# A change to a kernel

A Trainium2 kernel in raw Bass. Each change is traced through the code before it is run; then its result is given, and at the end why.

## The inputs

From the reference program:

~~~python
D_MODEL = 1024
BATCH = 1
SEQ = 512
DEPTH = 1
DEC_BATCH = 8
DEC_SEQ = 1
PAST_LEN = 4096
PAGE_SIZE = 128
MIX_WIDTH = D_MODEL
GM_WIDTH = MIX_WIDTH // 2
CV_WIDTH = MIX_WIDTH - GM_WIDTH
GM_HEADS = 4
GM_HEAD_DIM = GM_WIDTH // GM_HEADS
CHUNK = 128
CV_GROUPS = 4
CONV_WIDTH = 31
IN_COLS = 2 * GM_WIDTH + 2 * CV_WIDTH
N_MEM = 256
XA_HEADS = 4
XA_HEAD_DIM = D_MODEL // XA_HEADS
N_GROUPS = 4
EXPERTS_PER_GROUP = 8
TOP_K_IN_GROUP = 2
EXPERT_FF = D_MODEL // 4
EPS = 1e-6
kernel_name = "hymba_gmlp_conformer_memxattn_hmoe_step"
~~~

The reference program's inputs, by name, type and shape:

~~~text
x_prompt: float32 [1, 512, 1024]
x_sample: float32 [8, 1, 1024]
mem_prompt: float32 [1, 256, 1024]
cache_conv: float32 [1, 8, 30, 512]
cache_mem_k: float32 [1, 8, 256, 4, 256]
cache_mem_v: float32 [1, 8, 256, 4, 256]
norm_mix_g: float32 [1, 1024]
w_in: float32 [1, 1024, 2048]
gm_ln_g: float32 [1, 4, 128]
gm_ln_b: float32 [1, 4, 128]
gm_ws: float32 [1, 4, 128, 128]
gm_bs: float32 [1, 4, 128]
conv_w: float32 [1, 31, 512]
conv_b: float32 [1, 512]
cv_ln_g: float32 [1, 512]
cv_ln_b: float32 [1, 512]
w_out: float32 [1, 1024, 1024]
norm_mem_g: float32 [1, 1024]
norm_xa_g: float32 [1, 1024]
xa_wq: float32 [1, 1024, 1024]
xa_wk: float32 [1, 1024, 1024]
xa_wv: float32 [1, 1024, 1024]
xa_wo: float32 [1, 1024, 1024]
norm_ffn_g: float32 [1, 1024]
router_g: float32 [1, 1024, 4]
router_g_b: float32 [1, 4]
router_e: float32 [1, 1024, 4, 8]
router_e_b: float32 [1, 4, 8]
exp_w1: float32 [1, 4, 8, 1024, 256]
exp_w3: float32 [1, 4, 8, 1024, 256]
exp_w2: float32 [1, 4, 8, 256, 1024]
final_norm_g: float32 [1024]
~~~

## The kernel

This version passes the check below. Parts that the changes do not touch are left out, as marked.

~~~python
from contextlib import ExitStack
import numpy as np
import concourse.bass as bass
from concourse import mybir
F32 = mybir.dt.float32
F32R = mybir.dt.float32r
I32 = mybir.dt.int32
ALU = mybir.AluOpType
ACT = mybir.ActivationFunctionType
AX_X = mybir.AxisListType.X
P = 128
D = 1024
KT_D = D // P
SEQ = 512
NS = 8
T = SEQ + NS
HT = T // 2
R = NS * 4
TILES = [(0, P), (P, P), (2 * P, P), (3 * P, P), (SEQ, NS)]
NT = len(TILES)
GM = 512
HEADS = 4
TAPS = 31
# ... lines 24 to 28 left out
NG, NE = 4, 8
EXPERTS = NG * NE
FF = 256
EPS = 1e-6
CHUNK = 2048
SLOT_BYTES = 4 * CHUNK
RAW = 4
BAND = 32
CAP = P // 2
# ... lines 38 to 43 left out
PAIRS = len(ROUNDS)
FIXED = 28
assert ROUNDS[-1][-1] + 1 == FIXED and PAIRS % 2 == 0
OVER = 2 * T // CAP
MORE_ITEMS = EXPERTS - FIXED + OVER
COLS = PAIRS + MORE_ITEMS // 2 + 2
LIST = BAND
# ... lines 51 to 61 stand in the diff
FIRST = [P * q + n * (P // len(r)) for q, r in enumerate(ALL_ROUNDS) for n in range(len(r))]
HEAVY, MIDDLE, LIGHT = ([p for p in range(STATIC, EXPERTS) if CAPS[p] == c] for c in (P, P // 2, P // 4))
BY_RANK = HEAVY + MIDDLE + LIGHT + list(range(STATIC))
# ... lines 65 to 69 left out
    out, at = [], 0
# ... lines 71 to 80 left out
LOGIT_BAND = P // 2
W_IN_COLS = [1024, 1536, 1280, 1792, 512, 768, 0, 256]
STREAM = ([("x", 0), ("x", 1)] + [("w_in", i) for i in range(8)] + [("mem", 0)]
# ... lines 84 to 91 left out
HOME = [HOMES.get(key, c % RAW) for c, key in enumerate(STREAM)]
BEFORE = [next((b for b in range(c - 1, -1, -1) if HOME[b] == HOME[c]), None) for c in range(len(STREAM))]
AT = {key: c for c, key in enumerate(STREAM)}
# ... lines 95 to 102 left out
               ("wq", 7), ("score", 3)]
            + [("pv", i) for i in range(4)] + [("wo",) + u for u in WO_UNITS])
MM_AT = {key: m for m, key in enumerate(MM_ORDER)}
# ... lines 106 to 112 stand in the diff
            + [f"t{j}{b}" for j in range(NT) for b in range(2)])
TA_AT = {key: a for a, key in enumerate(TA_ORDER)}
# ... lines 115 to 123 left out
def trunk_kernel(nc, a, outs):
# ... lines 125 to 127 left out
    y_rows = nc.dram_tensor("y_rows", (2 * T, D), F32, kind="Internal").ap()
    with ExitStack() as ctx:
        def sem(name):
            return ctx.enter_context(nc.semaphore(name))
        base = (nc.sbuf_base + 63) // 64 * 64
# ... lines 133 to 138 left out
        def at(name, shape, dt, offset):
            return nc.alloc_sbuf_tensor_at(name, shape, dt, offset=offset)
        def sb(name, shape, dt=F32):
            return at(name, shape, dt, room(4 * int(np.prod(shape[1:]))))
# ... lines 143 to 148 left out
        ROW = 4 * T
        xh_at, xl_at, x_at, ch_at, cl_at = (room(8 * ROW) for _ in range(5))
# ... lines 151 to 165 left out
        ones = sb("ones", [P, P])
        upper = sb("upper", [P, P])
# ... lines 168 to 179 left out
        s_at = room(2048 + 4 * 4 * NS * TAPS)
# ... lines 181 to 192 left out
        ids = sb("ids", [P, COLS], I32)
        gids = sb("gids", [P, COLS], I32)
        of_slot = sb("of_slot", [P, 2, COLS])
# ... lines 196 to 198 left out
        gk = sb("gk", [P, KT_D])
# ... lines 200 to 203 left out
        tok_ss = sb("tok_ss", [P, NT])
        diag = at("diag", [P, NT, P], F32, z_at)
        band = sb("band", [P, BAND])
        two_rows = sb("two_rows", [P, NS, NS])
# ... lines 208 to 213 stand in the diff
        conv_sq = at("conv_sq", [P, 4, T], F32, ch_at + 4 * ROW)
        xs_rows = at("xs_rows", [NS, D], F32, cl_at)
# ... lines 216 to 259 left out
        both = route("both", [P, NT, EXPERTS])
        ptmp = route("ptmp", [P, NT, EXPERTS])
        wtmp = at("wtmp", [P, 2, NT, EXPERTS], F32, ch_at + 5120)
        place = route("place", [P, 2, NT])
# ... lines 264 to 267 left out
        count_to = route("count_to", [P, P])
# ... lines 269 to 274 left out
        con = route("con", [EXPERTS, 3])
# ... lines 276 to 278 left out
        less = route("less", [EXPERTS, EXPERTS])
# ... lines 280 to 283 left out
        at_rank = route("at_rank", [EXPERTS, EXPERTS])
        at_place = route("at_place", [EXPERTS, EXPERTS])
        beyond = route("beyond", [P, EXPERTS])
        first = route("first", [P, 2 * EXPERTS])
        at_own = route("at_own", [EXPERTS, EXPERTS])
        over_i = route("over_i", [EXPERTS, 2], I32)
        over_f = route("over_f", [EXPERTS, 1])
        through_of = route("through_of", [EXPERTS, EXPERTS])
        through = route("through", [P, EXPERTS])
        ends = at("ends", [P, OVER, EXPERTS], F32, s_at)
        ends_n = route("ends_n", [P, OVER])
        empty = route("empty", [P, COLS])
        w_ex = route("w_ex", [P, 3, NT])
        c_max = route("c_max", [P, 2])
        loops = route("loops", [P, 1])
        zone = [raw_at[0] + EXPERT_BYTES * i for i in range(5)]
        assert zone[3] == xh_at and zone[4] + EXPERT_BYTES <= ch_at and ch_at + SLOT_BYTES + EXPERT_BYTES <= glu_at
        e_at = [zone[0], zone[1], ch_at + SLOT_BYTES, zone[2], zone[4], zone[3]]
        w13_at = e_at + [kT_at]
        w2_at = [o + 2 * SLOT_BYTES for o in e_at] + [g1_at]
# ... lines 304 to 313 stand in the diff
        silu = at("silu", [P, FF], F32, s_at)
        gated = at("gated", [P, FF], F32, s_at + 1024)
        aT = at("aT", [P, 2, P], F32, s_at + 2048)
        yr = [at(f"yr{i}", [P, 2, D], F32, zone[0] + SLOT_BYTES * i) for i in range(NT)]
# ... lines 318 to 323 left out
        ps = [ctx.enter_context(nc.psum_tensor(f"ps{i}", [P, 2, 512], F32)) for i in range(4)]
        mm = ps[0:2]
        tv = [ps[2][:, b, :] for b in range(2)]
        ta = [ps[3][:, b, :] for b in range(2)]
# ... lines 328 to 340 left out
        tv_ready = sem("tv_ready")
        tv_used = sem("tv_used")
        ta_ready = sem("ta_ready")
        ta_used = sem("ta_used")
        own = sem("own")
# ... lines 346 to 394 left out
        x_stored = sem("x_stored")
# ... lines 396 to 398 left out
        hot_ready = sem("hot_ready")
        sum_ready = sem("sum_ready")
        rs_hot_ready = sem("rs_hot_ready")
        pass_ready = sem("pass_ready")
        gids_ready = sem("gids_ready")
        route_by_pe = sem("route_by_pe")
        route_by_dve = sem("route_by_dve")
# ... lines 406 to 413 left out
        xe_landed = [sem(f"xe_landed{i}") for i in range(ROWS)]
        xt_done = sem("xt_done")
        xa_ready = sem("xa_ready")
        xv_ready = sem("xv_ready")
        hid_ready = sem("hid_ready")
        gate_ready = sem("gate_ready")
        silu_ready = sem("silu_ready")
# ... lines 421 to 451 left out
        def raw_in(eng, key):
            c = AT[key]
            loads = sum(int(STREAM[i][0] != "x" and STREAM[i] != ("w_in", 0)) for i in range(c + 1) if HOME[i] == HOME[c])
# ... lines 455 to 470 left out
        block = ctx.enter_context(nc.Block())
        @block.sync
        def _(sp):
            def load(c):
# ... lines 475 to 481 left out
                else:
# ... lines 483 to 487 left out
                    elif was == "mem":
                        sp.wait_ge(tv_ready, TV_AT["mem3"] + 1)
# ... lines 490 to 510 left out
            first = raw[HOME[AT[("w_in", 0)]]]
            piece = CHUNK // FIRST_PARTS
            for i in range(FIRST_PARTS):
                c = slice(i * piece, (i + 1) * piece)
                k = slice(i * KT_D // FIRST_PARTS, (i + 1) * KT_D // FIRST_PARTS)
                sp.dma_start(first[:, c], a["weights"][0, :, c]).then_inc(first_in[i], 16)
# ... lines 517 to 520 left out
            for c in range(AT[("w_in", 1)], len(STREAM)):
                if c > AT[("w_in", 1)]:
                    load(c)
                if c == 4:
                    sp.dma_start(wsT[:], a["ws_turned"]).then_inc(consts_in, 16)
                    sp.dma_start(conv_s[:], a["cache_turned"]).then_inc(consts_in, 16)
                    for dst, src in ((bs_all[:], a["gm_bs"]), (ln_g[:].rearrange("p (h c) -> p h c", h=HEADS), a["gm_ln_g"]),
                                     (ln_b[:].rearrange("p (h c) -> p h c", h=HEADS), a["gm_ln_b"])):
                        sp.dma_start(dst, src[0:1].broadcast_to([P, HEADS, P])).then_inc(consts_in, 16)
# ... lines 530 to 559 left out
            def load_down(s, e):
                sp.dma_start(w2s[s][:].rearrange("p k d -> p (k d)").rearrange("p (o f) -> p o f", o=1),
                             w2[bass.ds(e, 1)].rearrange("o p f -> p o f")).then_inc(w2_in[s], 16)
# ... lines 563 to 572 left out
            sp.wait_ge(tv_ready, TV_AT["so1"] + 1)
# ... lines 574 to 579 left out
            load_down(3, 3)
            sp.wait_ge(ta_ready, len(TA_ORDER))
            load_gate_up(4, 4)
# ... lines 583 to 592 stand in the diff
            for q, places in enumerate(ROUNDS):
                coming = [p + RING for p in places if p + RING < FIXED]
                if coming:
                    which = [expert_at(p) for p in coming]
                    for h, free in enumerate((gate_ready, hid_ready)):
# ... lines 598 to 603 stand in the diff
            sp.wait_ge(route_made, 4)
            sp.wait_ge(pass_ready, 1)
            loops_n = sp.value_load(more[0:1, 0:1], min_val=1, max_val=TURNS)
# ... lines 607 to 619 left out
            sp.dma_start(fin_g[:], a["final_norm_g"].rearrange("(o d) -> o d", o=1).broadcast_to([P, D])).then_inc(fg_in, 16)
# ... lines 621 to 627 left out
            rows = y_rows.rearrange("(t k) d -> t k d", k=2)
            for t, (t0, n) in enumerate(TILES[:4]):
                sp.dma_start(yr[t][:], rows[t0:t0 + n]).then_inc(yr_in[t], 16)
# ... lines 631 to 646 left out
        def _(act):
# ... lines 648 to 650 left out
            def take(name):
                assert TA_ORDER[ta_n[0]] == name
                ta_n[0] += 1
                act.wait_ge(ta_ready, ta_n[0])
                return ta[(ta_n[0] - 1) % 2]
# ... lines 656 to 664 left out
            def root(n):
                act.wait_ge(tv_used, TV_AT[("lv1", "rs3")[n]] + 1)
# ... lines 667 to 670 left out
            first = raw[HOME[AT[("w_in", 0)]]]
            piece = CHUNK // FIRST_PARTS
            for i in range(FIRST_PARTS):
                c = slice(i * piece, (i + 1) * piece)
                act.wait_ge(first_in[i], 32)
                act.activation(w_h[0][:, c], first[:, c], ACT.Copy).then_inc(w_first_h, 1)
# ... lines 677 to 808 left out
            def values_out(h):
                m = MM_AT[("pv", h)]
                act.wait_ge(mm_ready, m + 1)
                act.activation(xH[:, 2 * h:2 * h + 2, 0:SEQ], mm[m % 2][:], ACT.Copy).then_inc(oh_ready, 1)
# ... lines 813 to 840 left out
            for b in range(2):
                act.wait_ge(tv_ready, TV_AT[f"so{b}"] + 1)
                ins = act.activation(of_samples(xH, b), own_rows(tv[TV_AT[f"so{b}"] % 2]), ACT.Copy)
            ins.then_inc(oh_ready, 1)
            act.dma_start(gk[:], a["norm_ffn_g"][0].rearrange("(p k) -> p k", k=KT_D)).then_inc(r_in, 16)
            act.dma_start(r_bias[:, 0:NG], a["router_g_b"][0:1, :].broadcast_to([P, NG])).then_inc(r_in, 16)
# ... lines 847 to 854 left out
            for b, (t0, n) in enumerate(LOGIT_HALVES):
                rows = slice(b * LOGIT_BAND, b * LOGIT_BAND + NG + EXPERTS)
                last = act.activation(lg_rows[:, t0:t0 + n], src[rows, 0:n], ACT.Copy)
            last.then_inc(ta_used, 1)
            act.wait_ge(tv_used, TV_AT["r2"] + 1)
            act.activation(rs5[:], rs5[:], ACT.Sqrt).then_inc(rs_root, 1)
            for j, (t0, n) in enumerate(TILES):
# ... lines 862 to 868 left out
                act.dma_start(x_rows[t0:t0 + n, :], x2[0:n, j, :]).then_inc(x_stored, 16)
            act.wait_ge(g_dif, 2)
            act.activation(w_ex[:, 0, :], w_ex[:, 0, :], ACT.Exp).then_inc(g_exp, 1)
            def columns_left(q, j, old=True):
                act.wait_ge(xt_done, q + 1)
                if old:
                    act.wait_ge(hid_ready, q - 1)
# ... lines 876 to 878 left out
            def silu_of(q, j, rs, old=True):
                act.wait_ge(gate_ready, q + 1)
                if old:
# ... lines 882 to 889 stand in the diff
                    columns_left(q + 1, (q + 1) % 2, q + 1 >= 2)
            act.wait_ge(pass_ready, 1)
# ... lines 892 to 913 left out
        def _(dve):
            own_n = [0]
            def link(ins):
                own_n[0] += 1
                ins.then_inc(own, 1)
                dve.wait_ge(own, own_n[0])
            tv_n = [0]
            def take(name):
                assert TV_ORDER[tv_n[0]] == name, (name, TV_ORDER[tv_n[0]])
                tv_n[0] += 1
                dve.wait_ge(tv_ready, tv_n[0])
                return tv[(tv_n[0] - 1) % 2]
# ... lines 926 to 935 left out
            def mean(n):
                for b in range(2):
                    src = take((f"lv{b}", f"rs{2 + b}")[n])
                    dve.tensor_scalar(rstd[:, b, :], src[:, 0:HT], 1.0 / (GM, D)[n], EPS, ALU.mult, ALU.add).then_inc(tv_used, 1)
# ... lines 940 to 944 left out
            dve.memset(ones[:], 1.0).then_inc(dve_made, 1)
# ... lines 946 to 981 left out
            for b in range(2):
                src = take(f"rs{b}")
                dve.tensor_copy(rstd[:, b, :], src[:, 0:HT]).then_inc(tv_used, 1)
# ... lines 985 to 1247 left out
            dve.tensor_copy(s_p[:], src[0:R, 0:MEM]).then_inc(tv_used, 1)
            dve.wait_ge(tv_used, TV_AT["ss"] + 1)
# ... lines 1250 to 1259 left out
            last.then_inc(tv_used, 1)
            for b in range(2):
                src = take(f"or{b}")
                dve.tensor_copy(o_s[:, 512 * b:512 * b + 512], src).then_inc(tv_used, 1)
            for b in range(2):
                src = own_rows(take(f"so{b}"))
                dve.wait_ge(oh_ready, 5)
                dve.tensor_tensor(of_samples(xL, b), src, of_samples(xH, b).bitcast(F32), ALU.subtract).then_inc(tv_used, 1)
            residual(3, 0)
            src = take("con")
            dve.tensor_copy(con[:], src[0:EXPERTS, 0:3]).then_inc(tv_used, 1)
# ... lines 1271 to 1279 left out
            dve.scalar_tensor_tensor(rs5[0:NS, 4:5], src[0:NS, NT + 4:NT + 5], 1.0 / D, rs5[0:NS, 4:5], ALU.mult,
                                     ALU.add).then_inc(tv_used, 1)
# ... lines 1282 to 1291 left out
            dve.scalar_tensor_tensor(logits[0:NS, 4, :], src[0:NS, 4 * W:5 * W], rs5[0:NS, 4:5], r_bias[0:NS],
                                     ALU.mult, ALU.add).then_inc(tv_used, 1)
            dve.wait_ge(tv_used, TV_AT["lg"] + 1)
            def over(x, w):
# ... lines 1296 to 1298 left out
            dve.tensor_tensor(g_ex[:], g_log, over(g_max[:], NG), ALU.subtract).then_inc(g_dif, 1)
# ... lines 1300 to 1319 left out
            link(dve.tensor_tensor(both[:], who[:, 0], who[:, 1], ALU.add))
            link(dve.tensor_tensor(run_sum[:, 1, :], both[:, 0, :], both[:, 1, :], ALU.add))
            link(dve.tensor_tensor(run_sum[:, 2, :], run_sum[:, 1, :], both[:, 2, :], ALU.add))
            dve.tensor_tensor(run_sum[:, 3, :], run_sum[:, 2, :], both[:, 3, :], ALU.add).then_inc(who_ready, 1)
# ... lines 1324 to 1329 stand in the diff
            dve.scalar_tensor_tensor(key_p[:], mm[0][0:EXPERTS, 0, EXPERTS:EXPERTS + 1], float(EXPERTS), con[:, 0:1], ALU.mult, ALU.add)
# ... lines 1331 to 1336 stand in the diff
            ranks = mm[0][:, 1, 0:EXPERTS]
            dve.tensor_scalar(at_rank[:], ranks[0:EXPERTS], part_no[0:EXPERTS, 0:1], None, ALU.is_equal).then_inc(route_by_dve, 1)
            dve.wait_ge(route_by_dve, ROUTE_BY_DVE["at_place"])
            link(dve.tensor_tensor_reduce(at_own[:], at_place[:], place_cap[0:EXPERTS], 1.0, 0.0, ALU.mult, ALU.add, caps_p[:, 0:1]))
# ... lines 1341 to 1343 left out
            dve.tensor_copy(over_f[:], over_i[:, 1:2]).then_inc(route_by_dve, 1)
# ... lines 1345 to 1347 left out
            dve.wait_ge(route_by_pe, ROUTE_BY_PE["block"])
            link(dve.tensor_copy(first[:], mm[1][:, 0, 0:2 * EXPERTS]))
            cap_b = each(first[:, EXPERTS:2 * EXPERTS]).broadcast_to([P, NT, EXPERTS])
            dve.tensor_tensor(ptmp[:], src, cap_b, ALU.subtract).then_inc(tv_used, 1)
            dve.wait_ge(route_by_pe, ROUTE_BY_PE["starts"])
            link(dve.scalar_tensor_tensor(beyond[:], mm[1][:, 1, 0:EXPERTS], float(CAP), first[:, 0:EXPERTS], ALU.mult, ALU.subtract))
            dve.wait_ge(tv_used, TV_AT["pos"] + 1)
# ... lines 1355 to 1360 left out
            link(dve.tensor_reduce(place[:], wtmp[:], AX_X, ALU.add))
            link(dve.tensor_scalar(place_i[:], place[:], float(OVER_FIRST), None, ALU.add))
            dve.tensor_scalar(slot_i[:, 0], place_i[:], P - 1, None, ALU.bitwise_and)
            link(dve.tensor_scalar(slot_i[:, 1], place_i[:], 7, None, ALU.arith_shift_right))
# ... lines 1365 to 1370 stand in the diff
                return x.rearrange("p i t -> p (i t)").rearrange("p (u o) -> p u o", o=1).broadcast_to([P, 2 * NT, LIST])
            link(dve.tensor_tensor(hot_col[:].rearrange(flat), row_n[:, :, 0:LIST].broadcast_to([P, 2 * NT, LIST]),
                                   columns_of(slot_f[:, 1]), ALU.is_equal))
            dve.tensor_tensor(hot_no[:].rearrange(flat), hot_col[:].rearrange(flat), columns_of(ident_no[:]), ALU.mult)
            for i in range(2):
                slot_b = slot_f[:, 0, i, :].rearrange("p (t o) -> p t o", o=1).broadcast_to([P, NT, P])
                dve.tensor_tensor(row_hot[:, i], row_n.broadcast_to([P, NT, P]), slot_b, ALU.is_equal).then_inc(hot_ready, 1)
            rs_b = rs5[:].rearrange("p (o t u) -> p o t u", o=1, u=1).broadcast_to([P, 2, NT, LIST])
            dve.tensor_tensor(hot_two[:, :, :, 0, :], hot_col[:], rs_b, ALU.mult).then_inc(rs_hot_ready, 1)
# ... lines 1380 to 1383 left out
            link(dve.tensor_tensor(w_ex[:, 1, :], w_ex[:, 1, :], g_sum[:], ALU.mult))
            link(dve.reciprocal(wgt[:, 0, :], w_ex[:, 1, :]))
# ... lines 1386 to 1400 stand in the diff
            link(dve.tensor_tensor(ends[0:1], ends_b, items, ALU.is_le))
            link(dve.tensor_reduce(ends_n[0:1], ends[0:1], AX_X, ALU.add))
            dve.tensor_scalar(order[0:1, EXPERTS:EXPERTS + OVER], ends_n[0:1], float(EXPERTS - 1), None, ALU.min)
            total = through[0:1, EXPERTS - 1:EXPERTS]
            link(dve.tensor_scalar(loops[0:1], total, 0.0, 1.0, ALU.is_gt, ALU.add))
# ... lines 1406 to 1416 stand in the diff
                if old:
                    dve.wait_ge(at_done, q)
                dve.scalar_tensor_tensor(gated[:], ta[1][:, 0:FF], rs, silu[:], ALU.mult, ALU.mult).then_inc(gated_ready, 1)
            def act_columns_out(q, old=True):
# ... lines 1421 to 1423 left out
                dve.tensor_copy(aT[:], ta[0][:, 0:2 * P].rearrange("p (k t) -> p k t", k=2)).then_inc(at_ready, 1)
            def rows_out(q, i, weight):
                for b in range(2):
# ... lines 1427 to 1434 stand in the diff
                    columns_right(q + 1, (q + 1) % 2, q + 1 >= 2)
                act_columns_out(q, q >= 1)
                rows_out(q, q % ROWS, of_slot[:, 1, q:q + 1])
# ... lines 1438 to 1473 left out
        def _(pe):
            tv_n, ta_n = [0], [0]
            def open_tv(name):
                assert TV_ORDER[tv_n[0]] == name, (name, TV_ORDER[tv_n[0]])
                if tv_n[0] >= 2:
                    pe.wait_ge(tv_used, tv_n[0] - 1)
                tv_n[0] += 1
                return tv[(tv_n[0] - 1) % 2]
# ... lines 1482 to 1514 left out
            def sums():
                pe.wait_ge(sq_added, 8)
                for b in range(2):
                    out = open_tv(f"rs{2 + b}")
                    pe.matmul(out[:, 0:HT], ones[:], sumsq[:, b * HT:(b + 1) * HT], start=True, stop=True).then_inc(tv_ready, 1)
# ... lines 1520 to 1553 left out
            def kept_busy(out, count):
                for _ in range(count):
                    pe.matmul(out, ones[:], ones[:], start=True, stop=True)
# ... lines 1557 to 1586 left out
            def conv_taps():
                def one_tap(k, r):
                    rows = slice(r * BAND, (r + 1) * BAND)
# ... lines 1590 to 1605 left out
                for r in range(4):
                    rows = slice(r * BAND, (r + 1) * BAND)
# ... lines 1608 to 1746 left out
            last.then_inc(tv_ready, 1)
# ... lines 1748 to 1752 left out
            last.then_inc(tv_ready, 1)
            half_of_wo(3, 0, range(4))
            pe.wait_ge(tv_used, TV_AT["sp"] + 1)
            out_s = [open_tv(f"or{b}") for b in range(2)]
            for i in (0, 1, 2, 3, 4, 5, 6, 7):
                last = sample_values(i)
                if i in (5, 7):
                    last.then_inc(tv_ready, 1)
# ... lines 1761 to 1778 left out
            for b in range(2):
                pe.wait_ge(tv_used, TV_AT[f"or{b}"] + 1)
# ... lines 1781 to 1783 left out
                last.then_inc(tv_ready, 1)
# ... lines 1785 to 1787 left out
            pe.wait_ge(tv_used, TV_AT["so1"] + 1)
# ... lines 1789 to 1792 left out
            pe.matmul(out[0:EXPERTS, 2:3], cap_row[0:1, :], ones[0:1, 0:1], start=True, stop=True).then_inc(tv_ready, 1)
# ... lines 1794 to 1808 left out
            last.then_inc(tv_ready, 1)
            out = open_tv("lg")
            pe.wait_ge(ta_used, TA_AT["lg"] + 1)
            for j, (t0, n) in enumerate(TILES):
                last = turn(out[0:n, j * W:(j + 1) * W], lg_rows[:, t0:t0 + n], W)
            last.then_inc(tv_ready, 1)
# ... lines 1815 to 1818 left out
                        last = turn(out[0:n, k * P:(k + 1) * P], xT[:, 4 * b + k, t0:t0 + n])
                    last.then_inc(ta_ready, 1)
# ... lines 1821 to 1836 stand in the diff
            pe.wait_ge(route_by_dve, ROUTE_BY_DVE["at_rank"])
            pe.matmul(mm[1][:, 0, 0:EXPERTS], con[:, 1:2].broadcast_to([EXPERTS, P]), at_rank[:], start=True, stop=True)
            pe.matmul(mm[1][:, 0, EXPERTS:2 * EXPERTS], con[:, 2:3].broadcast_to([EXPERTS, P]), at_rank[:], start=True,
                      stop=True).then_inc(route_by_pe, 1)
            pe.wait_ge(route_by_dve, ROUTE_BY_DVE["over"])
            over_b = over_f[:].broadcast_to([EXPERTS, P])
            pe.matmul(mm[1][:, 1, 0:EXPERTS], over_b, upper[0:EXPERTS, 0:EXPERTS], start=True, stop=True)
            pe.matmul(mm[1][:, 1, EXPERTS:2 * EXPERTS], over_b, through_of[:], start=True, stop=True).then_inc(route_by_pe, 1)
# ... lines 1845 to 1872 stand in the diff
                    pe.wait_ge(gated_ready, q - 1)
                cap = P // len(loads)
                for h, ready in enumerate((gate_ready, hid_ready)):
                    for s, count in loads:
                        pe.wait_ge(w13_in[h][s], count * 16)
                    for k in range(KT_D):
                        for n, (s, _) in enumerate(loads):
                            half = slice(n * cap, (n + 1) * cap)
# ... lines 1881 to 1886 stand in the diff
                    pe.wait_ge(at_ready, q)
                rows = gated[:].rearrange("s (p k) -> s k p", k=2)
                for k in range(2):
                    last = turn(ta[0][:, k * P:(k + 1) * P], rows[:, k, :])
                last.then_inc(at_done, 1)
            def down(q, loads, old=True):
# ... lines 1893 to 1895 left out
                for s, count in loads:
                    pe.wait_ge(w2_in[s], count * 16)
                cap = P // len(loads)
                for b in range(2):
                    c = slice(512 * b, 512 * b + 512)
                    for k in range(2):
                        for n, (s, _) in enumerate(loads):
                            half = slice(n * cap, (n + 1) * cap)
                            last = pe.matmul(mm[1][half, b, :], aT[:, k, half], w2s[s][:, k, c], start=k == 0, stop=k == 1)
# ... lines 1905 to 1916 stand in the diff
                down(q, slots_of(q), q >= 1)
            pe.wait_ge(pass_ready, 1)
# ... lines 1919 to 1937 left out
        def _(pool):
# ... lines 1939 to 1943 left out
            pool.affine_select(out=ident[:], in_=ident[:], compare_op=ALU.not_equal, fill=1.0, base=0,
                               pattern=[[-1, P]], channel_multiplier=1).then_inc(pool_made, 1)
            pool.memset(upper[:], 1.0).then_inc(pool_made, 1)
            pool.wait_ge(pool_made, 3)
            pool.affine_select(out=upper[:], in_=upper[:], compare_op=ALU.is_gt, fill=0.0, base=0,
                               pattern=[[1, P]], channel_multiplier=-1).then_inc(pool_made, 1)
# ... lines 1950 to 1952 left out
            for i in range(2):
                pool.wait_ge(pool_made, 6 + 2 * i)
                pool.affine_select(out=two_rows[:], in_=two_rows[:], compare_op=ALU.not_equal, fill=1.0, base=-NS * i,
                                   pattern=[[-2 * NS, NS], [-1, NS]], channel_multiplier=1).then_inc(pool_made, 1)
                pool.affine_select(out=same_token[:], in_=same_token[:], compare_op=ALU.is_ge, fill=0.0, base=(NS - 1) * i,
                                   pattern=[[NS * (2 * i - 1), NS], [0, NS]], channel_multiplier=1 - 2 * i).then_inc(pool_made, 1)
            pool.wait_ge(consts_in, 16 * 6)
            pool.affine_select(out=wsT[:], in_=wsT[:], compare_op=ALU.is_ge, fill=0.0, base=0,
                               pattern=[[0, HEADS], [1, P]], channel_multiplier=-1).then_inc(masked, 1)
# ... lines 1962 to 1971 left out
            for h in range(HEADS):
# ... lines 1973 to 1977 left out
                pool.dma_start(qb[h % 2][:], q_rows[h:h + 1].broadcast_to([P, NS, XH_DIM])).then_inc(qb_in[h % 2], 16)
# ... lines 1979 to 1983 left out
            pool.iota(prio[:], pattern=[[-1, 8]], base=8, channel_multiplier=0,
                      allow_small_or_imprecise_dtypes=True).then_inc(route_made, 1)
            for row, values in ((rank_row, [BY_RANK.index(p) for p in range(EXPERTS)]),
                                (first_row, [FIRST[p] + CAPS[p] - OVER_FIRST for p in BY_RANK]),
                                (cap_row, [CAPS[p] for p in BY_RANK]), (place_cap, CAPS)):
                for n0, n, value, step in runs_of(values):
                    pool.iota(row[:, n0:n0 + n], pattern=[[step, n]], base=value, channel_multiplier=0,
                              allow_small_or_imprecise_dtypes=True)
            pool.iota(free_at[:, 1:, :], pattern=[[2, TURNS - 1], [1, 2]], base=PAIRS + 1, channel_multiplier=0)
            for r in range(2):
                pool.iota(free_at[:, 0, r:r + 1], pattern=[[0, 1]], base=FREE_AT[r], channel_multiplier=0)
            for e in range(STATIC):
# ... lines 1996 to 2001 stand in the diff
                      allow_small_or_imprecise_dtypes=True).then_inc(route_made, 1)
            pool.iota(count_to[:], pattern=[[1, P]], base=0, channel_multiplier=0,
                      allow_small_or_imprecise_dtypes=True).then_inc(route_made, 1)
            add_squares(1, 7)
            pool.wait_ge(tv_ready, TV_AT["r2"] + 1)
            pool.memset(xe[0][:], 0.0).then_inc(xe_zero, 1)
            pool.memset(xe[1][:], 0.0).then_inc(xe_zero, 1)
            def gather(i, index):
                pool.indirect_dma_start(out=xe[i][:], out_offset=None, in_=x_rows,
                                        in_offset=bass.IndirectOffsetOnAxis(ap=index, axis=0),
                                        bounds_check=T - 1, oob_is_err=False).then_inc(xe_landed[i], 16)
            def scatter(i, index):
                pool.indirect_dma_start(out=y_rows, out_offset=bass.IndirectOffsetOnAxis(ap=index, axis=0),
                                        in_=xe[i][:], in_offset=None, bounds_check=2 * T - 1,
                                        oob_is_err=False).then_inc(y_stored[i], 16)
# ... lines 2017 to 2024 stand in the diff
            pool.wait_ge(xe_zero, ROWS)
            for q in range(PAIRS):
                pool.wait_ge(xt_done, q + 1)
# ... lines 2028 to 2034 left out
            with pool.Fori(0, loops_n) as it:
                wait(y_ready, it * 4 + 2 * PAIRS)
                pool.tensor_copy(now[:], of_slot[:, :, bass.ds(it * 2 + PAIRS, 2)]).then_inc(rs_made, 1)
                for i in LOOP_ROWS:
                    wait(xe_landed[i], it * 16 + 16 * (scattered(i, PAIRS) + 1))
                    wait(y_stored[i], it * 16 + 16 * scattered(i, PAIRS))
                pool.tensor_copy(g_idx[:], gids[:, bass.ds(it * 2 + (PAIRS + 2), 2)]).then_inc(gi_made, 1)
                pool.tensor_copy(s_idx[:], ids[:, bass.ds(it * 2 + PAIRS, 2)]).then_inc(si_made, 1)
# ... lines 2043 to 2050 left out
            for i in LOOP_ROWS:
                wait(xe_landed[i], loops_n * 16 + 16 * (scattered(i, PAIRS) + 1))
# ... lines 2053 to 2106 left out
~~~

## The check

Each version is built for the chip and then run in the instruction-level simulator with its race detector on. The run must end, and the outputs must be finite and agree with the reference within bounds. A version can fail by a data race, a semaphore race, a deadlock, NaN or inf, wrong values, a read of memory that it has not written, or a refusal by the build. The simulator fills memory that was never written with NaN and refuses most reads of bytes that still belong to an earlier tile. The race detector takes semaphore waits and drains, with what follows from them, as order. Queue order serves between TensorE's matmuls and transposes, except in the row-tile case below; on another engine it does not order a compute instruction's write after an earlier compute instruction's read, whatever the distance. It also counts as data races, when nothing orders them, two engines on one PSUM bank and 32-partition quadrant, reads included; two matmuls from different row tiles of one tiling mode into one bank and quadrant; and two Pool instructions in which different Q7 cores both read or both write the same 16 partitions, the cores being counted from each operand's start partition. A wait on an engine's compute instruction covers its earlier compute instructions. Most reads of SBUF or PSUM bytes last written under another tensor's name are refused, padding included.

## Change 1, to the kernel above

~~~diff
--- before.py
+++ after.py
@@ -51,11 +51,12 @@
 assert COLS <= LIST
 RING = 7
 ROWS = 4
-ROUTE_BY_PE = {"count": 1, "rank": 2, "block": 3, "starts": 4, "place": 5}
-ROUTE_BY_DVE = {"less": 1, "at_place": 2, "at_rank": 3, "over": 4}
+ROUTE_BY_PE = {"first_pos": 1, "count": 2, "rank": 3, "block": 4, "starts": 5, "place": 6, "ids": 7, "of_slot": 8}
+ROUTE_BY_DVE = {"first_hot": 2, "less": 3, "at_place": 4, "at_rank": 5, "over": 6}
 TURNS = MORE_ITEMS // 4
 EXPERT_BYTES = 3 * SLOT_BYTES
 NOBODY = 1 << 20
+NO_TOKEN = 1 << 10
 STATIC_KEY = 1 << 20
 ALL_ROUNDS = ROUNDS + [(28, 29), (30, 31)]
 CAPS = [P // len(r) for r in ALL_ROUNDS for _ in r]
@@ -106,7 +107,7 @@
 TV_ORDER = (["rs0", "rs1"]
             + [f"v{j}" for j in range(NT)] + [f"mem{i}" for i in range(4)] + ["cs", "vs"] + [f"mix{h}" for h in range(4)]
             + ["lm0", "lm1", "lv0", "lv1", "kt0", "kt1", "kt2", "kt3"] + ["rs2", "rs3"]
-            + ["ss", "sp", "or0", "or1", "so0", "so1", "con", "r2", "lg", "pos", "ids", "rs_ids"])
+            + ["ss", "sp", "or0", "or1", "so0", "so1", "con", "r2", "lg", "first", "pos"])
 TV_AT = {key: v for v, key in enumerate(TV_ORDER)}
 TA_ORDER = (["tail"]
             + ["qs0", "qs1", "pt00", "pt01", "qs2", "pt10", "pt11", "qs3", "pt20", "pt21", "pt30", "pt31", "lg"]
@@ -208,6 +209,9 @@
         same_token = sb("same_token", [NS * NS, NS, NS])
         cs = sb("cs", [P, 4, NS])
         fin_ss = sb("fin_ss", [P, NT])
+        first_gids = sb("first_gids", [P, 1], I32)
+        first_no = sb("first_no", [P, NT, 2], F32R)
+        token_no = sb("token_no", [P, NT])
         cHf = at("cHf", [P, 8, T], F32, ch_at)
         cLf = at("cLf", [P, 8, T], F32, cl_at)
         dw = [at(f"dw{i}", [P, 2, PE_TAPS, BAND], F32, o) for i, o in enumerate((extra_at, v_at))]
@@ -304,10 +308,11 @@
         assert v_at == kT_at + SLOT_BYTES and g1_at + SLOT_BYTES <= g2_at + 4 * D
         w13 = [at(f"w13_{i}", [P, 2, KT_D, FF], F32, o) for i, o in enumerate(w13_at)]
         w2s = [at(f"w2_{i}", [P, 2, D], F32, o) for i, o in enumerate(w2_at)]
-        row_hot = at("row_hot", [P, 2, NT, P], F32R, ch_at)
+        row_hot = at("row_hot", [P, 2, NT, P], F32R, zone[3] + 2 * SLOT_BYTES)
         hot_col = at("hot_col", [P, 2, NT, LIST], F32, s_at)
         hot_no = at("hot_no", [P, 2, NT, LIST], F32R, s_at + 1280)
         hot_two = at("hot_two", [P, 2, NT, 2, LIST], F32, s_at + 2560)
+        first_hot = at("first_hot", [P, NT, 2, CAP], F32R, s_at + 2560)
         run_sum = at("run_sum", [P, NT - 1, EXPERTS], F32, ch_at + 6912)
         xe = [at(f"xe{i}", [P, D], F32, o) for i, o in enumerate((rstd_at, z_at, glu_at, glu_at + 4096))]
         xeT = [at(f"xeT{i}", [P, KT_D, P], F32, ch_at + 4096 * i) for i in range(2)]
@@ -583,10 +588,8 @@
             load_down(4, 4)
             sp.wait_ge(x_stored, 16 * NT)
             load_half(5, 5, 0)
-            for j in range(2):
-                sp.wait_ge(xe_landed[j], 16)
+            sp.wait_ge(xe_landed[0], 16)
             load_half(5, 5, 1)
-            load_down(5, 5)
             def expert_at(p):
                 return sp.value_load(order[0:1, bass.ds(p, 1)], min_val=0, max_val=EXPERTS - 1)
             sp.wait_ge(order_ready, 1)
@@ -598,6 +601,9 @@
                         sp.wait_ge(free, q + 1)
                         for p, e in zip(coming, which):
                             load_half(p % RING, e, h)
+                        if q == 0 and h == 0:
+                            sp.wait_ge(route_by_pe, ROUTE_BY_PE["of_slot"])
+                            load_down(5, 5)
                     sp.wait_ge(y_done, q + 1)
                     for p, e in zip(coming, which):
                         load_down(p % RING, e)
@@ -882,8 +888,8 @@
                     act.wait_ge(gated_ready, q)
                 act.activation(silu[:], mm[0][:, j, 0:FF], ACT.Silu, scale=rs).then_inc(silu_ready, 1)
             act.wait_ge(r_in, 48)
-            act.wait_ge(gids_ready, 1)
             columns_left(0, 0, False)
+            act.wait_ge(gids_ready, 3)
             for q in range(PAIRS):
                 silu_of(q, q % 2, of_slot[:, 0, q:q + 1], q >= 1)
                 if q + 1 < PAIRS:
@@ -1324,6 +1330,13 @@
             dve.tensor_copy(run_sum[:, 0, :], both[:, 0, :]).then_inc(sum_ready, 1)
             dve.tensor_tensor(w_ex[:, 0, :], e_max[:, 1, :], e_max[:, 0, :], ALU.subtract).then_inc(g_dif, 1)
             dve.wait_ge(route_made, 4)
+            token_b = token_no[:].rearrange("p (t o) -> p t o", o=1).broadcast_to([P, NT, 2])
+            dve.tensor_tensor(first_no[:], both[:, :, 0:2], token_b, ALU.mult).then_inc(route_by_dve, 1)
+            dve.wait_ge(route_by_pe, ROUTE_BY_PE["first_pos"])
+            first_pos = tv[TV_AT["first"] % 2][:, 0:2 * NT].rearrange("p (u o) -> p u o", o=1).broadcast_to([P, 2 * NT, CAP])
+            first_n = count_to[:, 0:CAP].rearrange("p (o r) -> p o r", o=1).broadcast_to([P, 2 * NT, CAP])
+            dve.tensor_tensor(first_hot[:].rearrange("p t e r -> p (t e) r"), first_n, first_pos,
+                              ALU.is_equal).then_inc(route_by_dve, 1)
             dve.wait_ge(route_by_pe, ROUTE_BY_PE["count"])
             counts = mm[0][:, 0, 0:EXPERTS]
             dve.tensor_copy(count_p[:], mm[0][0:EXPERTS, 0, EXPERTS:EXPERTS + 1])
@@ -1331,6 +1344,11 @@
             link(dve.scalar_tensor_tensor(key_f[:], counts[0:EXPERTS], float(EXPERTS), key_row[0:EXPERTS], ALU.mult, ALU.add))
             dve.tensor_scalar(less[:], key_f[:], key_p[:, 0:1], None, ALU.is_lt).then_inc(route_by_dve, 1)
             link(dve.tensor_scalar(more_than[:], key_f[:], key_p[:, 0:1], None, ALU.is_gt))
+            src = take("first")
+            for e in range(2):
+                rows = slice(CAP * e, CAP * e + CAP)
+                dve.tensor_scalar(first_gids[rows], src[rows, 16 + e:17 + e], float(NO_TOKEN), None,
+                                  ALU.add).then_inc((gids_ready, tv_used)[e], 1)
             link(dve.tensor_reduce(rank_p[:], more_than[:], AX_X, ALU.add))
             dve.tensor_scalar(at_place[:], rank_row[0:EXPERTS], rank_p[:, 0:1], None, ALU.is_equal).then_inc(route_by_dve, 1)
             dve.wait_ge(route_by_pe, ROUTE_BY_PE["rank"])
@@ -1365,6 +1383,7 @@
             link(dve.tensor_copy(slot_f[:], slot_i[:]))
             dve.wait_ge(route_made, 4)
             dve.wait_ge(vm_stored, 16)
+            dve.wait_ge(x_stored, 16 * NT)
             row_n = count_to[:].rearrange("p (o r) -> p o r", o=1)
             flat = "p i t c -> p (i t) c"
             def columns_of(x):
@@ -1386,15 +1405,22 @@
             link(dve.tensor_tensor(wgt[:, 1, :], wgt[:, 0, :], w_ex[:, 0, :], ALU.mult))
             dve.tensor_tensor(hot_two[:, :, :, 1, :].rearrange("p i t c -> p (i t) c"), hot_col[:].rearrange(flat),
                               columns_of(wgt[:]), ALU.mult).then_inc(rs_hot_ready, 1)
-            src = take("ids")
-            link(dve.tensor_scalar(empty[:], src[:, 0:COLS], 0.0, float(NOBODY), ALU.is_equal, ALU.mult))
-            dve.scalar_tensor_tensor(ids[:], src[:, 0:COLS], -1.0, empty[:], ALU.add, ALU.add).then_inc(tv_used, 1)
-            dve.wait_ge(tv_used, TV_AT["ids"] + 1)
-            dve.tensor_scalar(gids[:], ids[:], 1, None, ALU.arith_shift_right).then_inc(gids_ready, 1)
             dve.wait_ge(route_by_pe, ROUTE_BY_PE["place"])
             dve.tensor_copy(order[0:1, 0:EXPERTS], mm[0][0:1, 1, EXPERTS:2 * EXPERTS]).then_inc(order_ready, 1)
-            src = take("rs_ids")
-            dve.tensor_copy(of_slot[:], src[:, 0:2 * LIST].rearrange("p (w c) -> p w c", w=2)[:, :, 0:COLS]).then_inc(tv_used, 1)
+            dve.wait_ge(route_by_pe, ROUTE_BY_PE["ids"])
+            listed = mm[1][:, 0, P:P + COLS]
+            link(dve.tensor_scalar(empty[:], listed, 0.0, float(NOBODY), ALU.is_equal, ALU.mult))
+            link(dve.scalar_tensor_tensor(ids[:], listed, -1.0, empty[:], ALU.add, ALU.add))
+            dve.tensor_scalar(gids[:], ids[:], 1, None, ALU.arith_shift_right).then_inc(gids_ready, 1)
+            gk_b = gk[:, 4:8].rearrange("p (k o) -> p k o", o=1).broadcast_to([P, 4, P])
+            def columns_right(q, j, old=True):
+                dve.wait_ge(xt_done, q + 1)
+                if old:
+                    dve.wait_ge(hid_ready, q - 1)
+                dve.tensor_tensor(xeT[j][:, 4:8, :], tv[1].rearrange("p (k t) -> p k t", k=4), gk_b, ALU.mult).then_inc(xv_ready, 1)
+            columns_right(0, 0, False)
+            dve.wait_ge(route_by_pe, ROUTE_BY_PE["of_slot"])
+            dve.tensor_copy(of_slot[:], ta[0][:, 0:2 * LIST].rearrange("p (w c) -> p w c", w=2)[:, :, 0:COLS]).then_inc(gids_ready, 1)
             link(dve.tensor_copy(through[:], mm[1][:, 1, EXPERTS:2 * EXPERTS]))
             items = count_to[0:1, 0:OVER].rearrange("p (m o) -> p m o", o=1).broadcast_to([1, OVER, EXPERTS])
             ends_b = through[0:1].rearrange("p (o e) -> p o e", o=1).broadcast_to([1, OVER, EXPERTS])
@@ -1406,11 +1432,6 @@
             for i in range(1, OVER // 4):
                 link(dve.scalar_tensor_tensor(loops[0:1], total, 4.0 * i, loops[0:1], ALU.is_gt, ALU.add))
             dve.tensor_copy(more[0:1], loops[0:1]).then_inc(pass_ready, 1)
-            def columns_right(q, j, old=True):
-                dve.wait_ge(xt_done, q + 1)
-                if old:
-                    dve.wait_ge(hid_ready, q - 1)
-                dve.tensor_tensor(xeT[j][:, 4:8, :], tv[1].rearrange("p (k t) -> p k t", k=4), gk_b, ALU.mult).then_inc(xv_ready, 1)
             def gate_of(q, j, rs, old=True):
                 dve.wait_ge(silu_ready, q + 1)
                 dve.wait_ge(hid_ready, q + 1)
@@ -1427,8 +1448,6 @@
                     dve.wait_ge((y_half, y_done)[b], q + 1)
                     half = xe[i][:, 512 * b:512 * b + 512]
                     dve.scalar_tensor_tensor(half, mm[1][:, b, :], weight, half, ALU.mult, ALU.add).then_inc(y_ready, 1)
-            gk_b = gk[:, 4:8].rearrange("p (k o) -> p k o", o=1).broadcast_to([P, 4, P])
-            columns_right(0, 0, False)
             for q in range(PAIRS):
                 gate_of(q, q % 2, of_slot[:, 0, q:q + 1], q >= 1)
                 if q + 1 < PAIRS:
@@ -1821,16 +1840,24 @@
             pe.wait_ge(mm_used, len(MM_ORDER))
             kept_busy(mm[1][:, 1, 0:P], 4)
             pe.wait_ge(who_ready, 1)
+            pe.wait_ge(sum_ready, 1)
+            first = open_tv("first")
+            pe.matmul(first[:, 0:2 * NT], upper[:], both[:, :, 0:2], start=True, stop=False)
+            pe.matmul(first[:, 2:2 * NT], ones[:], run_sum[:, :, 0:2], start=False, stop=True).then_inc(route_by_pe, 1)
             pe.matmul(mm[0][:, 0, 0:EXPERTS], ones[:], run_sum[:, 3, :], start=True, stop=False)
             pe.matmul(mm[0][:, 0, 0:EXPERTS], ones[0:NS, :], both[0:NS, 4, :], start=False, stop=True)
             pe.matmul(mm[0][0:EXPERTS, 0, EXPERTS:EXPERTS + 1], run_sum[:, 3, :], ones[:, 0:1], start=True, stop=False)
             pe.matmul(mm[0][0:EXPERTS, 0, EXPERTS:EXPERTS + 1], both[0:NS, 4, :], ones[0:NS, 0:1], start=False,
                       stop=True).then_inc(route_by_pe, 1)
+            pe.wait_ge(route_by_dve, ROUTE_BY_DVE["first_hot"])
+            for j, (_, n) in enumerate(TILES):
+                last = pe.matmul(first[:, 16:18], first_hot[0:n, j].rearrange("p e r -> p (e r)"), first_no[0:n, j, :],
+                                 start=j == 0, stop=j == NT - 1)
+            last.then_inc(tv_ready, 1)
             kept_busy(mm[1][:, 1, 0:P], 2)
             pe.wait_ge(route_by_dve, ROUTE_BY_DVE["less"])
             pe.matmul(mm[0][:, 1, 0:EXPERTS], ones[0:EXPERTS, :], less[:], start=True, stop=True).then_inc(route_by_pe, 1)
             out = open_tv("pos")
-            pe.wait_ge(sum_ready, 1)
             pe.matmul(out[:, 0:NT * EXPERTS], upper[:], both[:].rearrange("p t e -> p (t e)"), start=True, stop=False)
             pe.matmul(out[:, EXPERTS:NT * EXPERTS], ones[:], run_sum[:].rearrange("p t e -> p (t e)"), start=False,
                       stop=True).then_inc(tv_ready, 1)
@@ -1845,28 +1872,27 @@
             pe.wait_ge(route_by_dve, ROUTE_BY_DVE["at_place"])
             pe.matmul(mm[0][0:1, 1, EXPERTS:2 * EXPERTS], part_no[0:EXPERTS, 0:1], at_place[:], start=True,
                       stop=True).then_inc(route_by_pe, 1)
-            def listed(name, hot, rows_of=lambda x: x):
-                out = open_tv(name)
+            def listed(out, hot, rows_of=lambda x: x):
                 for i in range(2):
-                    if name == "ids":
-                        pe.wait_ge(hot_ready, i + 1)
+                    pe.wait_ge(hot_ready, i + 1)
                     for j, (_, n) in enumerate(TILES):
                         moving = hot(n, i, j)
                         last = pe.matmul(out[:, 0:moving.shape[1]], rows_of(row_hot[0:n, i, j, :]), moving, start=(i, j) == (0, 0),
                                          stop=(i, j) == (1, NT - 1))
-                last.then_inc(tv_ready, 1)
+                last.then_inc(route_by_pe, 1)
             pe.wait_ge(ta_used, len(TA_ORDER))
             kept_busy(ta[1][:, 0:P], 20)
-            listed("ids", lambda n, i, j: hot_no[0:n, i, j, :])
-            pe.wait_ge(rs_hot_ready, 2)
-            listed("rs_ids", lambda n, i, j: hot_two[0:n, i, j].rearrange("p w c -> p (w c)"), lambda x: x.bitcast(F32))
+            listed(mm[1][:, 0, P:P + LIST], lambda n, i, j: hot_no[0:n, i, j, :])
+            def slot_lists():
+                pe.wait_ge(rs_hot_ready, 2)
+                listed(ta[0], lambda n, i, j: hot_two[0:n, i, j].rearrange("p w c -> p (w c)"), lambda x: x.bitcast(F32))
             def gathered_columns(i, gathers):
                 pe.wait_ge(xe_landed[i], 16 * gathers)
                 rows = xe[i][:].rearrange("s (p k) -> s k p", k=KT_D)
                 for k in range(KT_D):
                     last = turn(tv[k // 4][:, (k % 4) * P:(k % 4 + 1) * P], rows[:, k, :])
                 last.then_inc(xt_done, 1)
-            def hidden(q, j, loads, old=True):
+            def hidden(q, j, loads, old=True, between=None):
                 pe.wait_ge(xa_ready, q + 1)
                 pe.wait_ge(xv_ready, q + 1)
                 if old:
@@ -1881,6 +1907,8 @@
                             last = pe.matmul((mm[0][half, j, 0:FF], ta[1][half, 0:FF])[h], xeT[j][:, k, half], w13[s][:, h, k, :],
                                              start=k == 0, stop=k == KT_D - 1)
                     last.then_inc(ready, 1)
+                    if between and h == 0:
+                        between()
             def act_columns(q, old=True):
                 pe.wait_ge(gated_ready, q + 1)
                 if old:
@@ -1905,12 +1933,12 @@
                     last.then_inc((y_half, y_done)[b], 1)
             def slots_of(q):
                 return [(p % RING, p // RING + 1) for p in ROUNDS[q]]
-            kept_busy(ta[1][:, 0:P], 12)
+            kept_busy(ta[1][:, 0:P], 6)
             pe.wait_ge(tv_used, len(TV_ORDER))
             gathered_columns(0, 1)
             kept_busy(ta[1][:, 0:P], 4)
             for q in range(PAIRS):
-                hidden(q, q % 2, slots_of(q), q >= 2)
+                hidden(q, q % 2, slots_of(q), q >= 2, slot_lists if q == 0 else None)
                 if q + 1 < PAIRS:
                     gathered_columns((q + 1) % ROWS, (q + 1) // ROWS + 1)
                 act_columns(q, q >= 1)
@@ -1996,6 +2024,8 @@
                 pool.memset(key_row[:, e:e + 1], -float((e + 1) * STATIC_KEY))
             pool.iota(key_row[:, STATIC:], pattern=[[-1, EXPERTS - STATIC]], base=EXPERTS - STATIC - 1, channel_multiplier=0,
                       allow_small_or_imprecise_dtypes=True)
+            pool.iota(token_no[:], pattern=[[P, NT]], base=-NO_TOKEN, channel_multiplier=1,
+                      allow_small_or_imprecise_dtypes=True)
             pool.iota(part_no[:], pattern=[[0, 1]], base=0, channel_multiplier=1,
                       allow_small_or_imprecise_dtypes=True).then_inc(route_made, 1)
             pool.iota(ident_no[:], pattern=[[1, 2], [2 * P, NT]], base=1, channel_multiplier=2,
@@ -2017,8 +2047,10 @@
             pool.wait_ge(xe_zero, 2)
             pool.wait_ge(x_stored, 16 * NT)
             pool.wait_ge(gids_ready, 1)
-            for q in range(2):
-                gather(q, gids[:, q:q + 1])
+            pool.wait_ge(tv_used, TV_AT["first"] + 1)
+            gather(0, first_gids[:])
+            pool.wait_ge(gids_ready, 2)
+            gather(1, gids[:, 1:2])
             pool.wait_ge(pass_ready, 1)
             for i in range(2, ROWS):
                 pool.memset(xe[i][:], 0.0).then_inc(xe_zero, 1)
~~~

### Trace

1. Hunks in order.
- Constants: ROUTE_BY_PE has eight stages, ROUTE_BY_DVE six; NO_TOKEN is added.
- TV_ORDER gains "first" and loses "ids" and "rs_ids".
- New SBUF: first_gids, first_no, token_no, and first_hot at s_at+2560. row_hot moves from ch_at to zone[3]+16384.
- SP waits only for xe_landed[0], and load_down(5,5) moves behind "of_slot".
- ACT waits gids_ready 3, after columns_left(0).
- DVE builds first_no, first_hot, first_gids; waits x_stored; reads the id list from mm[1] and of_slot from ta[0]; runs columns_right(0) earlier.
- PE gains the "first" matmuls; slot_lists moves inside hidden(0).
- Pool adds token_no and gathers xe[0] by first_gids.

2. Stage counts. PE increments route_by_pe after first_pos 1, count 2, rank 3, block 4, starts 5, place 6, the id list 7, slot lists 8, the order of the dict. On DVE first_no gives 1, first_hot 2, less 3, at_place 4, at_rank 5, over 6. All agree.

3. tv slots. Let "first" have index n, "pos" n+1. `open_tv("first")` waits tv_used n-1, so "r2" is consumed and its bank is free. `open_tv("pos")` waits n, so "lg" is consumed. "first" raises tv_ready once, at its second use. The e=1 instruction of first_gids raises tv_used once. `take("first")` comes ahead of the "pos" consumption, whose tv_used stands later. `len(TV_ORDER)` is then reached at "pos".

4. Could DVE and PE meet in the bank of "first"? DVE reads first_pos after stage 1. PE then works in mm[0] and returns to columns 16:18 only after `ROUTE_BY_DVE["first_hot"]`, whose increment completes that read. The new `start=True` clears the bank's bits, as the Trainium skill says for first_mm, but the old columns are dead. DVE's two reads wait on tv_ready while PE moves to the other tv bank. No meeting.

5. Data of the first list. PE waits who_ready and sum_ready, so both and run_sum 0 to 3 are written. Columns 0:10 get `upper` times both, and columns 2:10 add the tile prefixes: 4 tiles by 2 experts is 8. `upper` keeps f>p, so positions are exclusive counts from 0. first_hot[token, e, r] is r == position; first_no is (token-1024) if routed, else 0. Row 64e+r, column 16+e, is token-1024 or 0; adding 1024 gives the token or 1024. 1024 exceeds T-1 = 519, so that row is skipped and keeps the memset's zero. Tile 4, partition 3: 512+3-1024 = -509, which yields 515. Magnitudes stay within 1024, below those of hot_no, which is also F32R. The rows agree with list column 0 if round 0 is places 0 and 1 with cap 64; the ROUNDS lines are left out.

6. token_no is made by Pool ahead of part_no's route_made; the DVE waits route_made 4, and its final increment follows the iota on the same engine, so it covers it. The link on both precedes first_no. The one PSUM operand of first_hot is first_pos; partition starts 0 and 64 are legal and match in input and output.

7. first_hot occupies 5*2*64*4 = 2560 bytes, s_at+2560 to s_at+5120, inside a room of 6016. hot_two covers exactly those bytes later. Does PE still read first_hot then? DVE took "first" on tv_ready, so those matmuls ended. Before, the bytes held something from the sample convolution by the size of the room; its names are left out. `vm_stored` is now waited after first_hot is written. Whether vm lies in those bytes is in left-out lines. The printed lines show no conflict, so this stays a residual risk.

8. row_hot spans zone[3]+16384 to +21504, 5120 bytes. The added `dve.wait_ge(x_stored, 16 * NT)` waits for ACT's stores of x2. ACT's next wait, g_dif 2, was met by DVE earlier, so no cycle arises there. The next writer is load_down(5,5), which waits route_by_pe 8, after PE's last read of row_hot. load_half(5,5) covers +0 to +16384 and does not touch it.

9. Earlier load_half(5,5,1): xe_landed[0] now arrives before the lists. Does something live in +8192 to +16384 until then? In the old order `through`, `ends_n` and `loops` were written after that load could start, so the route area that holds them is elsewhere by the printed order; x2 is covered by x_stored. Nothing printed collides.

10. xeT[0], ch_at to +4096, is written by ACT and DVE after xt_done 1. PE gave that after the id matmuls, hence after hot_ready 2. row_hot no longer lies there. wtmp and run_sum start at ch_at+5120 and above. gk was loaded under r_in; DVE already needs r_bias from that same semaphore for the logits, though its wait is left out.

11. Deadlock around round 0. DVE publishes gids (gids_ready 2) and then waits xt_done 1. PE needs tv_used in full, already given by "pos", and xe_landed[0]. Pool issues gather(0) after gids_ready 1 and tv_used n+1, neither dependent on columns_right. PE then runs hidden(0) h=0, slot_lists (rs_hot_ready 2 already raised), h=1. DVE meets of_slot 8, raises gids_ready 3, and ACT's silu_of(0) runs. SP waits gate_ready 1 and then stage 8; both follow from PE without SP's next loads. Slot 5's w2 count is 1 before the refill, place 12. The chain closes.

12. PSUM in the new places. The id list goes to mm[1] bank 0, columns 128:160, after hot_ready; DVE's linked copy of `first` from that bank precedes hot_ready. mm[1] bank 1 keeps `through`, which DVE reads before gate_of, while down(0) needs at_ready from later DVE work. hidden(0) writes mm[0] bank 0, whose counts DVE read long before; bank 1's order row is copied before columns_right(0), and hidden(1) follows act_columns(0) in order. ta[0] is next written by act_columns(0), after gated_ready, which follows the of_slot copy. ta[1] is not read by others meanwhile.

13. gids_ready increments are first_gids e=0, gids, of_slot, all on DVE and ordered. Pool's wait 1 plus tv_used covers both halves; wait 2 covers gids column 1. ACT's wait 3 covers of_slot, and links between cover DVE's own use. id, empty and gids are each linked.

14. No fault follows from the printed lines. The riskiest new access is row_hot over x2's former bytes, closed by the x_stored wait before and by load_down(5,5) behind "of_slot". The left-out occupant of s_at+2560 is the main doubt. The forecast is that the version passes.

Verdict before the run: it passes the check (chance of passing: 77 in 100).

### Result

The version failed with a data race.

~~~text
RaceCondition: Single-core race (core 0)
WRITE(silu_220) without proper synchronization with prior op WRITE(ends_188) which is DVE instruction #560, but this WRITE is only synchronized with DVE instructions through #558.
Prior Instruction I-2619 : DVE TensorTensor wait:S[own]>=79 out=[dt.float32@ends_188_set:[[512, 1], [1, 512]]] in=[dt.float32@through_187_set:[[32, 1], [0, 16], [1, 32]], dt.float32@count_to_163_set:[[128, 1], [1, 16], [0, 32]]] op=AluOpType.is_le  update:S[own]++1
Current Instruction I-1365 : ACT Activation wait:S[gate_ready]>=1 out=[dt.float32@silu_220_set:[[256, 128], [1, 256]]] in=[dt.float32@ps0_set:[[1024, 128], [1, 256]], 0, dt.float32@of_slot_91_set:[[52, 128], [1, 1]], 0] func=ActivationFunctionType.Silu  update:S[silu_ready]++1
~~~

## Trying a fix

`silu` fills s_at to s_at+1024. `ends` starts at s_at too and takes 16*32*4 = 2048 bytes. The current instruction is ACT's first `silu_of` write; the prior one is DVE #560, the `is_le` write of `ends`. ACT is ordered only through #558, which fits the `of_slot` copy, with the `through` copy as #559 between them. Before the change, `columns_right(0, 0, False)` stood after `more`, so `xv_ready`, and through it `gate_ready`, put `silu` behind `ends` and its reduction. The change moved it ahead of them. The repair can order ACT after the last use of `ends`. `pass_ready` does that, and also holds `columns_left(1)` behind the remaining routing work as before. Moving `ends` would rest on left-out placements. `gated` and `aT` are DVE's own later writes, behind its links.

~~~diff
--- before.py
+++ after.py
@@ -891,4 +891,5 @@
             columns_left(0, 0, False)
             act.wait_ge(gids_ready, 3)
+            act.wait_ge(pass_ready, 1)
             for q in range(PAIRS):
                 silu_of(q, q % 2, of_slot[:, 0, q:q + 1], q >= 1)
~~~

The increment of `pass_ready` is on the `more` copy, after `ends` is written and reduced, so both precede `silu`. DVE reaches it from `of_slot` through its own links, needing nothing from `silu_of`; `columns_left(0, 0, False)` already ran, so `hidden(0)` and the slot lists can finish and no cycle arises. No count or space changes. The remaining risk is a second overlap behind this one in left-out lines, such as in the earlier loads or the first scatter. Chance of passing: 82 in 100.

The patched version passed the check.

The passing run confirms the cause and shows no second fault behind it; the patched version was not run on a chip. The patch cures the overlap but adds more order than needed: `silu_of(0)` also waits for the `loops` and `more` instructions, and the wait on `gids_ready` 3 becomes redundant. Another place to mend is the offset of `ends`: `s_at + 3072` clears `silu`, `gated` and `aT` and ends at `s_at + 5120`, inside the room of 6016 bytes. It shares bytes with `hot_two`, whose last read by PE precedes `ROUTE_BY_PE["of_slot"]`, on which DVE waits before it writes `ends`. That version was not run, and it rests on no left-out tensor of that room being in use there at that time.

## Why change 1 failed

The deciding rule is that a wait orders only up to the instruction it covers; the check's text and the message state it. Before the change the order came by way of `xv_ready`, with no wait written for `ends` itself.

A chip could be harmed: the Trainium skill's architecture page says engines run in parallel, ordered only by semaphores. Either partition 0 of `silu` gets `ends` values, or `ends_n` sums Silu results (not run).

The trace in hindsight. Step 11 stopped short. It says "raises gids_ready 3, and ACT's silu_of(0) runs" and treats the release only as a deadlock question. Step 13 adds "ACT's wait 3 covers of_slot", which is true, but nobody asked which DVE writes come after that increment and what `silu` overlaps.

Step 9 lists `through`, `ends_n` and `loops` and omits `ends`, the one of that group placed explicitly at `s_at`. The offsets of `ends` and `silu` and the DVE line that writes `ends` are all printed.

Step 13 is also wrong that gids is linked: `empty` and `ids` are, while `gids` only increments `gids_ready`. Step 7 examined only `s_at+2560` upward, so step 14 named the wrong doubt; the patched version passed with `first_hot` where it was. Step 14's opening, that no fault follows from the printed lines, is false.

To carry over. When a call that raises a semaphore is moved earlier on its engine, list the instructions it used to follow and check whether the engines it releases write bytes that those instructions read or write, or read bytes that those instructions write, overlapping offsets under other names included. Where they do, some other wait must order the two.
